# A change to a kernel

A Trainium2 kernel in raw Bass. Each change is traced through the code before it is run; then its result is given, and at the end why.

## The inputs

From the reference program:

~~~python
D_MODEL = 1024
BATCH = 1
SEQ = 2048
DEPTH = 2
CHUNK = 64
EPS = 1e-6
NEG_INF = -1e30
S5_WIDTH = D_MODEL // 2
S5_GROUP = 16
S5_GROUPS = S5_WIDTH // S5_GROUP
S5_STATE = 64
S5_DT_MIN = 1e-3
S5_DT_MAX = 1e-1
SWA_HEAD_DIM = 64
SWA_HEADS = (D_MODEL // 2) // SWA_HEAD_DIM
SWA_KV_HEADS = 2
SWA_GROUP = SWA_HEADS // SWA_KV_HEADS
SWA_WIDTH = SWA_HEADS * SWA_HEAD_DIM
SWA_KV_WIDTH = SWA_KV_HEADS * SWA_HEAD_DIM
SWA_WINDOW = 128
WIN_CHUNKS = SWA_WINDOW // CHUNK
KEY_BLOCK = WIN_CHUNKS * CHUNK
T5_BUCKETS = 32
T5_MAX_DIST = SWA_WINDOW
EVEN_IN = 2 * S5_WIDTH + 2 * SWA_WIDTH + 2 * SWA_KV_WIDTH
EVEN_MIX = S5_WIDTH + SWA_WIDTH
GLA_HEADS = 4
GLA_DK = D_MODEL // 8
GLA_DV = D_MODEL // 4
GLA_K_WIDTH = GLA_HEADS * GLA_DK
GLA_V_WIDTH = GLA_HEADS * GLA_DV
GLA_GATE_RANK = 16
GLA_TAU = 16.0
ODD_IN = 2 * GLA_K_WIDTH + 2 * GLA_V_WIDTH + GLA_GATE_RANK
ODD_MIX = GLA_V_WIDTH
N_EVEN = (DEPTH + 1) // 2
N_ODD = DEPTH // 2
~~~

The reference program's inputs, by name, type and shape:

~~~text
x: float32 [1, 2048, 1024]
norm_w: float32 [2, 1024]
final_norm: float32 [1024]
rel_bias_table: float32 [32, 8]
ev_w_in: float32 [1, 1024, 2304]
ev_w_out: float32 [1, 1024, 1024]
s5_lam_re: float32 [1, 32, 64]
s5_lam_im: float32 [1, 32, 64]
s5_log_dt: float32 [1, 32]
s5_b_re: float32 [1, 32, 64, 16]
s5_b_im: float32 [1, 32, 64, 16]
s5_c_re: float32 [1, 32, 16, 64]
s5_c_im: float32 [1, 32, 16, 64]
s5_d: float32 [1, 512]
s5_w_glu: float32 [1, 512, 512]
s5_b_glu: float32 [1, 512]
swa_sinks: float32 [1, 8]
od_w_in: float32 [1, 1024, 3088]
od_w_out: float32 [1, 1024, 1024]
gla_w_a2: float32 [1, 16, 512]
gla_b_a: float32 [1, 512]
gla_norm: float32 [1, 1024]
~~~

## The kernel

This version passes the check below. Parts that the changes do not touch are left out, as marked.

~~~python
import math
from contextlib import ExitStack
import numpy as np
import concourse.bass as bass
from concourse import mybir
F32 = mybir.dt.float32
F32R = mybir.dt.float32r
ALU = mybir.AluOpType
ACT = mybir.ActivationFunctionType
AX_X = mybir.AxisListType.X
ds = bass.ds
LN_EXP = "natural_log_exp_and_others"
EXP_TANH = "exp_and_others"
P = 128
SEQ = 2048
# ... lines 16 to 22 left out
GRP = 16
NGRP = S5_W // GRP
ST = 64
TS = P // GRP
NC = SEQ // TS
# ... lines 28 to 63 left out
class Chain:
    def __init__(self, eng, sem):
        self.eng, self.sem, self.base, self.n, self.i, self.per = eng, sem, 0, 0, None, 0
    def value(self, k):
        return self.base + k if self.i is None else self.base + self.i * self.per + k
    def link(self, op):
        self.n += 1
        op.then_inc(self.sem, 1)
        self.eng.wait_ge(self.sem, self.value(self.n))
# ... lines 73 to 76 left out
        self.base, self.n, self.i, self.per = self.base + self.n, 0, i, per
# ... lines 78 to 81 left out
    def leave(self, count):
        self.base, self.n, self.i = self.base + count * self.per, 0, None
class Core:
# ... lines 85 to 98 left out
    def sems(self, name, n):
        return [self.sem(f"{name}{i}") for i in range(n)]
class Gate:
    def __init__(self, nc, c, base, ht_hi_at, ht_lo_at):
        at = lambda name, off, shape, dt=F32: nc.alloc_sbuf_tensor_at("glu_" + name, shape, dt, offset=base + int(off * 1024))
# ... lines 104 to 110 left out
        self.g_in, self.ga_in, self.att_in = c.sems("glu_g_in", 3), c.sems("glu_ga_in", NB), c.sems("glu_att_in", NB)
# ... lines 112 to 116 left out
cols = lambda b: slice(b * BLK, (b + 1) * BLK)
by_step = lambda ap: ap.rearrange("p (c s) -> p s c", s=TS)
in_steps = lambda ap: ap.rearrange("p (s c) -> p s c", s=TS)
# ... lines 120 to 132 left out
def by_state(a):
# ... lines 134 to 136 left out
    dt = np.broadcast_to(a["s5_log_dt"], (ST, NGRP))
    dt = np.concatenate([twice(dt), pairs(dt)], axis=1)
    skip = np.zeros((P, 48), np.float32)
    skip[0:GRP, 0:NGRP] = a["s5_d"].reshape(NGRP, GRP).T
# ... lines 141 to 151 left out
def even_layer(nc, prm, scr, ht_hi, ht_lo, cst, base, glu):
# ... lines 153 to 162 left out
    NQ = NGRP // 2
    TB = 16
    S_IN, S_OUT = (lambda s: 40 + 3 * s), (lambda s: 43 + 3 * s)
    A0 = 38
    LOAD_W = {8 * (g - 1) - 2 * (g in (9, 17)): g for g in range(3, N_GRP)}
    SPLIT_W = {8 * (g - 1) + 4 - 4 * (g in (9, 17)): g for g in range(3, N_GRP)}
    NCH = SEQ // CHUNK
# ... lines 170 to 175 stand in the diff
        if g == G_K:
            return scr["k_pad"][:, CHUNK + b * BLK:CHUNK + (b + 1) * BLK]
        if g == G_V:
            return scr["v_pad"][:, CHUNK + b * BLK:CHUNK + (b + 1) * BLK]
        if g < G_GA:
# ... lines 181 to 183 left out
    with ExitStack() as ctx:
        c = Core(nc, ctx, "ev_")
        K1 = 1024
        at = lambda name, off, shape, dt=F32: nc.alloc_sbuf_tensor_at("ev_" + name, shape, dt, offset=base + int(off * K1))
# ... lines 188 to 198 left out
        A = 28
        tab = at("s5_tables", A, [P, 2, 3 * P])
        cs = at("s5_cos_sin", A + 3, [P, 2, 2, NC])
        ut = at("s5_u", A + 7, [P, 2, NC])
        v_sw, v_rot = at("s5_v_swapped", A + 10, [P, NC]), at("s5_v_turned", A + 11, [P, NC])
        z, z_sw = at("s5_z", A + 12, [P, NC]), at("s5_z_swapped", A + 13, [P, NC])
        pz = at("s5_pz", A + 14, [P, NC + 1])
        e = at("s5_gelu", A + 15.25, [P, NC])
        go = at("s5_out", A + 16.25, [P, 2, NC])
# ... lines 208 to 215 stand in the diff
        bx0, bx1 = at("s5_bbar0", B + 6.25, [P, NGRP, GRP]), at("s5_bbar1", B + 8.25, [P, NGRP, GRP])
        sc_all = at("s5_of_group", B + 10.25, [P, 16, 48])
        sc = {n: sc_all[:, k] for k, n in enumerate(("dt", "lre", "lim", "d", "a", "th", "k", "r", "cos", "sin", "t1", "t2",
                                                     "wr", "wi"))}
        prod = at("s5_products", B + 13.25, [P, 4, 128])
# ... lines 221 to 234 stand in the diff
        vk = at("at_v_by_key", B + 8.5, [P, 2, P])
        bias = at("at_bias", B + 9.5, [P, 4, KEYS])
        s = at("at_scores", B + 11.5, [P, 2, 4, KEYS])
        pt = at("at_probs_turned", B + 15.5, [P, 4, P])
        o = at("at_out", B + 17.5, [P, 2, 4, 2 * CHUNK])
        th = at("gate_tanh", B + 21.5, [P, BLK])
        small = at("at_small", B + 23.5, [P, 13, 4])
# ... lines 242 to 244 left out
        table, oneh, dvec = (at("at_table", 46.75, [BUCKETS, HEADS]), at("at_onehot", A + 16.25, [BUCKETS, NREL]),
                             at("at_by_distance", A + 17.25, [HEADS, NREL]))
# ... lines 247 to 251 left out
        ps_vin = bank[0][:, 0:NC]
        ps_y = bank[0][:, NC:2 * NC]
        ps_bt = bank[2][:, 0:2 * P].rearrange("p (k t) -> p k t", k=2)
        ps_k = bank[3][0:GRP, 0:2 * P].rearrange("p (k t) -> p k t", k=2)
# ... lines 256 to 259 left out
        x_in, w_in, u_stored, stored = c.sems("x_in", XB), c.sem("w_in"), c.sems("u_stored", 2), c.sems("stored", 4)
        (made, nrow_in, ssq_done, var_done, rstd_done, xn_done, turned, hi_done, lo_done, w_hi_done, w_ready, acc_full,
         acc_free, th_done) = (c.sem(n) for n in (
            "made", "nrow_in", "ssq_done", "var_done", "rstd_done", "xn_done", "turned", "hi_done", "lo_done", "w_hi_done",
            "w_ready", "acc_full", "acc_free", "th_done"))
        (chain, pchain, prm_in, bc_in, exp_dt, a_ready, exp_r, th_ready, trig, y_ready,
         bx_ready, zero_in, bp_ready, b_turned, bm_ready, bst, cp_ready, k_done, ker_copied, ker_ready, cqst,
         cs_made) = (c.sem("s5_" + n) for n in (
# ... lines 268 to 274 stand in the diff
            "v_done", "v_swapped", "z_ready", "z_swapped", "pz_ready", "y_done", "squared", "arg_ready", "tanh_done", "g_ready"))
        g_st = c.sems("s5_g_st", 2)
        (set_in, dist_in, dist_ready, dist_sb, dist_out, bias_in, achain, s_done, m_ready, e_done, r_ready, p_ready, p_turned,
         pt_ready, v_turned, v_ready, o_done, o_read) = (c.sem("at_" + n) for n in (
            "set_in", "dist_in", "dist_ready", "dist_sb", "dist_out", "bias_in", "chain", "s_done", "m_ready", "e_done",
            "r_ready", "p_ready", "p_turned", "pt_ready", "v_turned", "v_ready", "o_done", "o_read"))
        at_in, o_st = c.sems("at_in", 2), c.sems("at_o_st", 2)
# ... lines 282 to 288 stand in the diff
                def load_x(t):
                    if t >= XB:
                        sp.wait_ge(turned, 2 * (t - XB) + 2)
                    sp.dma_start(xt[:, t % XB], prm["x"][t * P:(t + 1) * P, :]).then_inc(x_in[t % XB], 16)
# ... lines 293 to 296 left out
                def store_acc(n):
                    g, b = accs[n]
                    if g < G_K:
                        sp.wait_ge(acc_free, n + 1)
                        if b % 2 == 1:
                            h = half_of(g, b)
                            sp.dma_start(u_steps[g * P:(g + 1) * P, :, (b - 1) * GLU_C:(b + 1) * GLU_C],
                                         ustage[:, h].rearrange("p (s c) -> p s c", s=TS)).then_inc(u_stored[h], 16)
                    else:
                        sp.wait_ge(acc_free, n + 1)
                        sp.dma_start(target(g, b), stage[:, n % 4]).then_inc(stored[n % 4], 16)
                def store_bm(q):
                    dst = scr["tab"][2 * q:2 * q + 2].rearrange("g p c -> p g c")
                    sp.wait_ge(bm_ready, q + 1)
# ... lines 311 to 318 stand in the diff
                        sp.dma_start(scr["toep"][2 * q + j][:, :, AHEAD:STRIDE],
                                     ker[:, 2 * (q % 2) + j].unsqueeze(1).broadcast_to([GRP, TS, P])).then_inc(toep_st[q % 2], 16)
# ... lines 321 to 333 stand in the diff
                    sp.wait_ge(cqst, 16 * (i // 2 + 1))
                    q = i // 2
                    sp.wait_ge(toep_st[q % 2], 32 * (q // 2 + 1))
                    sp.wait_ge(zero_in, 16)
                    sp.dma_start(tab[:, j, 0:2 * P], scr["tab"][i]).then_inc(ld[j], 16)
                    shifted = scr["toep"][i].rearrange("i k c -> i (k c)")[:, AHEAD:AHEAD + TS * (STRIDE - GRP)]
                    sp.dma_start(tab[:, j, 2 * P:3 * P], shifted.rearrange("i (k c) -> k i c", k=TS)[:, :, 0:P]).then_inc(ld[j], 16)
                    sp.dma_start(cs[:, j].rearrange("p k c -> p (k c)"),
                                 scr["cs"][i].rearrange("st k c -> st (k c)").unsqueeze(0).broadcast_to([2, ST, 2 * NC])
                                 ).then_inc(ld[j], 16)
                    sp.dma_start(ut[:, j], u_steps[i * GRP:(i + 1) * GRP].rearrange("i s c -> s i c")).then_inc(ld[j], 16)
                def store_g(i):
                    sp.wait_ge(g_ready, i + 1)
                    sp.dma_start(g_steps[i * GRP:(i + 1) * GRP].rearrange("i s c -> s i c"), go[:, i % 2]
                                 ).then_inc(g_st[i % 2], 16)
                def store_zeros():
                    sp.wait_ge(zero_made, 1)
                    sp.dma_start(scr["toep"].rearrange("g i k c -> (g i k) c").rearrange("(p m) c -> p m c", p=P)[:, :, 0:AHEAD],
                                 zeros[:, 0:AHEAD].unsqueeze(1).broadcast_to([P, NGRP, AHEAD])).then_inc(zero_in, 16)
# ... lines 353 to 358 left out
                def set_attention():
                    sp.wait_ge(bst, TAB_ALL)
                    sp.wait_ge(cqst, TAB_ALL)
                    for k in range(2):
                        sp.wait_ge(toep_st[k], TOEP_ALL)
                    with nc.allow_non_contiguous_dma(reason="small parameters"):
                        sk = prm["swa_sinks"].rearrange("o (kv pair jp) -> o jp kv pair", kv=2, jp=2)
                        for jp in range(2):
                            for kv in range(2):
                                sp.dma_start(sink[jp * CHUNK:(jp + 1) * CHUNK, 2 * kv:2 * kv + 2],
                                             sk[0:1, jp, kv, :].broadcast_to([CHUNK, 2])).then_inc(set_in, 16)
                def spread_distances():
                    sp.wait_ge(dist_sb, 1)
                    sp.dma_start(scr["dist"].rearrange("(h q m) -> h q m", h=HEADS, q=CHUNK),
                                 dvec[:].unsqueeze(1).broadcast_to([HEADS, CHUNK, NREL])).then_inc(dist_out, 16)
# ... lines 374 to 413 left out
                def load_g(b):
                    for k in range(2):
                        sp.wait_ge(g_st[k], 16 * (NGRP // 2))
# ... lines 417 to 420 left out
                sp.dma_start(cst["ident"][:], prm["ident"]).then_inc(ident_in, 16)
                load_w(0)
                sp.dma_start(nrow[:], prm["norm_w"][0].rearrange("(o d) -> o d", o=1).broadcast_to([P, D])).then_inc(nrow_in, 16)
# ... lines 424 to 436 left out
                for p in range(12, p_end):
# ... lines 438 to 459 left out
                    if p == TB + 2 * NQ + 5:
# ... lines 461 to 463 left out
                    if p == TB + 5:
                        spread_distances()
                    if p == TB + 2 * NQ + 13:
# ... lines 467 to 489 left out
                for k in range(2):
                    sp.wait_ge(g_st[k], 16 * (NGRP // 2))
                    sp.wait_ge(o_st[k], 16 * (NT // 2))
            @block.gpsimd
            def _(pool):
# ... lines 495 to 499 left out
                def inverse(t):
                    pool.wait_ge(ssq_done, t + 1)
                    g.tensor_tensor(var[:, t:t + 1], ssq[:, t:t + 1], eps, ALU.add).then_inc(var_done, 1)
                    pool.wait_ge(var_done, t + 1)
                    g.tensor_tensor(rstd[:, t:t + 1], var[:, t:t + 1], half, ALU.pow).then_inc(rstd_done, 1)
                def cmul(out, a, b, n):
# ... lines 506 to 509 left out
                    ch.link(g.tensor_tensor(t[3], a[1], b[0], ALU.mult))
                    ch.mark(g.tensor_tensor(out[0], t[0], t[1], ALU.subtract))
                    ch.link(g.tensor_tensor(out[1], t[2], t[3], ALU.add))
                def powers(tr, ti, count):
                    one = lambda t, n: t[:, :, n:n + 1]
                    n = 1
                    while n < count:
                        w = (one(tr, n).broadcast_to([P, 16, n]), one(ti, n).broadcast_to([P, 16, n]))
                        cmul((tr[:, :, n + 1:2 * n + 1], ti[:, :, n + 1:2 * n + 1]), (tr[:, :, 1:n + 1], ti[:, :, 1:n + 1]), w, n)
                        n *= 2
                        yield
                def turns():
                    pair = lambda n: sc_all[:, n, 32:48].unsqueeze(2)
                    names = ("dt", "lre", "lim", "d", "a", "th", "k", "r", "cos", "sin", "t1", "t2", "wr", "wi")
# ... lines 524 to 526 left out
                    a, b = (col("cos"), col("sin")), (col("t1"), col("t2"))
                    for step in range(3):
                        dst = (one(fine_r, 1), one(fine_i, 1)) if step == 2 else b
                        cmul(dst, a, a, 1)
                        a, b = b, a
                        yield
                    for tr, ti in ((fine_r, fine_i), (crs_r, crs_i)):
                        ch.mark(g.memset(tr[:, :, 0], 1.0))
                        ch.link(g.memset(ti[:, :, 0], 0.0))
                    yield from powers(fine_r, fine_i, 16)
                    cm = lambda o_, i_: g.tensor_tensor(o_, i_, one(fine_r, 0), ALU.mult)
                    ch.mark(cm(one(crs_r, 1), one(fine_r, 16)))
                    ch.link(cm(one(crs_i, 1), one(fine_i, 16)))
                    yield
                    yield from powers(crs_r, crs_i, 8)
                    cmul((crs_r[:, :, 9:16], crs_i[:, :, 9:16]), (crs_r[:, :, 1:8], crs_i[:, :, 1:8]),
                         (one(crs_r, 8).broadcast_to([P, 16, 7]), one(crs_i, 8).broadcast_to([P, 16, 7])), 7)
                    yield
                def cos_sin(r):
                    shape = [P, 2, 16, 16]
                    q = slice(2 * r, 2 * r + 2)
                    if r == 0:
# ... lines 549 to 560 stand in the diff
                    ch.link(g.tensor_tensor(cos, cos, tmp, ALU.subtract))
                    ch.link(g.tensor_tensor(tmp, ci, fr, ALU.mult))
                    g.tensor_tensor(sin, sin, tmp, ALU.add).then_inc(cs_made, 1)
                rest = turns()
                for t in range(NT):
# ... lines 566 to 578 left out
            def _(act):
# ... lines 580 to 582 left out
                def load_bc():
                    act.dma_start(y01[:].rearrange("p k g i -> p k (g i)"), prm["s5_c"]).then_inc(bc_in, 16)
                    for to, src in ((b0, prm["s5_b"][0]), (bx1, prm["s5_b"][1])):
# ... lines 586 to 596 left out
                def split(g):
                    act.wait_ge(w_in, 16 * (g + 1))
                    if g >= 2:
                        act.wait_ge(acc_full, last_of[g - 2] + 1)
                    a.copy(w_hi[g % 2][:], w_raw[:]).then_inc(w_hi_done, 1)
                def evacuate(n):
                    g, b = accs[n]
                    act.wait_ge(acc_full, n + 1)
                    if g < G_K:
# ... lines 606 to 610 left out
                        out = ustage[:, h].rearrange("p (s c) -> p c s", s=TS)[:, b % 2 * GLU_C:(b % 2 + 1) * GLU_C, :]
                        a.copy(out, acc[n % 3][:].rearrange("p (c s) -> p c s", s=TS)).then_inc(acc_free, 1)
# ... lines 613 to 622 left out
                def exp_group_step():
                    act.wait_ge(prm_in, 16)
                    a.activation(sc["dt"], sc["dt"], ACT.Exp).then_inc(exp_dt, 1)
                def exp_decay():
                    act.wait_ge(a_ready, 1)
                    a.activation(sc["r"], sc["a"], ACT.Exp).then_inc(exp_r, 1)
                    a.activation(r8[:], sc["a"], ACT.Exp, scale=float(TS)).then_inc(exp_r, 1)
                def sines():
                    act.wait_ge(th_ready, 1)
                    a.activation(sc["sin"], sc["th"], ACT.Sin).then_inc(trig, 1)
                    a.activation(sc["cos"], sc["t1"], ACT.Sin).then_inc(trig, 1)
                    a.preload_act_table_set(EXP_TANH)
                def copy_bm(q):
                    act.wait_ge(b_turned, q + 1)
                    if q:
                        act.wait_ge(bst, 16 * q)
                    a.copy(bm[:], ps_bt).then_inc(bm_ready, 1)
                def copy_ker(q):
                    act.wait_ge(k_done, q + 1)
                    if q >= 2:
                        act.wait_ge(toep_st[q % 2], 32 * (q // 2))
                    a.copy(ker[:, 2 * (q % 2):2 * (q % 2) + 2], ps_k).then_inc(ker_copied, 1)
# ... lines 645 to 656 left out
                def gelu_square(i):
                    act.wait_ge(y_done, i + 1)
                    act.wait_ge(v_done, min(i + 2, NGRP))
# ... lines 660 to 753 left out
            def _(dve):
# ... lines 755 to 757 left out
                tt = lambda o_, a, b, op: ch.link(d.tensor_tensor(o_, a, b, op))
                ts = lambda o_, a, x, y, q, r=ALU.bypass: ch.link(d.tensor_scalar(o_, a, x, y, q, r))
# ... lines 760 to 765 left out
                def lower(t):
                    for h in range(2):
                        dve.wait_ge(hi_done, 2 * t + h + 1)
                        sl = (slice(None), slice(4 * h, 4 * h + 4), slice(t * P, (t + 1) * P))
                        d.tensor_tensor(ht_lo[sl], x_pt[2 * (t % 2) + h], ht_hi.ap().bitcast(F32)[sl],
                                        ALU.subtract).then_inc(lo_done, 1)
                def cmul(out, a, b, n):
                    t = [prod[:, k, 0:NGRP * n].rearrange("p (g m) -> p g m", m=n) for k in range(4)]
# ... lines 774 to 776 left out
                    ch.link(d.tensor_tensor(t[3], a[1], b[0], ALU.mult))
                    ch.mark(d.tensor_tensor(out[0], t[0], t[1], ALU.subtract))
                    ch.link(d.tensor_tensor(out[1], t[2], t[3], ALU.add))
                def set_up():
                    f = sc
                    dve.wait_ge(prm_in, 16)
                    ts(f["lre"], f["lre"], -1e-4, None, ALU.min)
                    yield
# ... lines 785 to 789 left out
                    ts(f["k"], f["th"], 1.0 / (2.0 * math.pi), big, ALU.mult, ALU.add)
                    ts(f["k"], f["k"], -big, None, ALU.add)
                    yield
                    for part in two_pi_parts():
                        ch.link(d.scalar_tensor_tensor(f["th"], f["k"], -part, f["th"], ALU.mult, ALU.add))
                    top = 3.1415925
                    ts(f["th"], f["th"], top, -top, ALU.min, ALU.max)
                    ts(f["t1"], f["th"], math.pi / 2, None, ALU.add)
                    ts(f["t2"], f["t1"], math.pi, -2.0 * math.pi, ALU.is_gt, ALU.mult)
                    tt(f["t1"], f["t1"], f["t2"], ALU.add)
                    ts(f["t1"], f["t1"], top, -top, ALU.min, ALU.max)
                    dve.sem_inc(th_ready, 1)
                    yield
                    g = slice(0, NGRP)
# ... lines 804 to 806 left out
                    tt(w["wr"], w["wr"], w["wi"], ALU.add)
                    ch.link(d.reciprocal(w["k"], w["wr"]))
                    yield
                    yield
# ... lines 811 to 815 left out
                    ch.mark(d.tensor_tensor(pr[:, :, 1], w["r"], w["cos"], ALU.mult))
                    tt(pi[:, :, 1], w["r"], w["sin"], ALU.mult)
                    yield
                    n = 1
                    while n < TS:
                        m = (pr[:, :, n:n + 1].broadcast_to([P, NGRP, n]), pi[:, :, n:n + 1].broadcast_to([P, NGRP, n]))
                        cmul((pr[:, :, n + 1:2 * n + 1], pi[:, :, n + 1:2 * n + 1]), (pr[:, :, 1:n + 1], pi[:, :, 1:n + 1]), m, n)
                        n *= 2
                        yield
                    t1, t2 = prod[:, 0, 0:NGRP], prod[:, 1, 0:NGRP]
                    ts(w["a"], pr[:, :, 1], -1.0, None, ALU.add)
                    ch.mark(d.tensor_tensor(t1, w["a"], w["lre"], ALU.mult))
                    tt(t2, pi[:, :, 1], w["lim"], ALU.mult)
                    tt(t1, t1, t2, ALU.add)
                    tt(w["wr"], t1, w["k"], ALU.mult)
                    yield
                    ch.mark(d.tensor_tensor(t1, pi[:, :, 1], w["lre"], ALU.mult))
                    tt(t2, w["a"], w["lim"], ALU.mult)
# ... lines 834 to 839 stand in the diff
                    wr, wi = (w[n].unsqueeze(2).broadcast_to(full) for n in ("wr", "wi"))
                    ch.mark(d.tensor_tensor(bx0[:], b0[:], wr, ALU.mult))
                    tt(bt[:], bx1[:], wi, ALU.mult)
                    yield
                    tt(bx0[:], bx0[:], bt[:], ALU.add)
                    ch.mark(d.tensor_tensor(bt[:], b0[:], wi, ALU.mult))
                    tt(bx1[:], bx1[:], wr, ALU.mult)
                    yield
# ... lines 848 to 886 stand in the diff
                def silu(n):
                    r = silu_of(n)
                    dve.wait_ge(th_done, r + 1)
                    dve.wait_ge(stored[n % 4], 16 * (n // 4 - 4))
                    d.scalar_tensor_tensor(stage[:, n % 4], th[:], 1.0, acc[n % 3][:], ALU.add, ALU.mult).then_inc(acc_free, 1)
                def scan(i):
                    j = i % 2
                    cos, sin = cs[:, j, 0], cs[:, j, 1]
                    dve.wait_ge(v_swapped, 2 * i + 2)
                    ch.mark(d.tensor_tensor(v_rot[:], ps_vin, cos, ALU.mult))
                    tt(v_sw[:], v_sw[:], sin, ALU.mult)
                    tt(v_rot[:], v_rot[:], v_sw[:], ALU.add)
                    d.tensor_tensor_scan(z[:], r8[:, i:i + 1].broadcast_to([P, NC]), v_rot[:], 0.0, ALU.mult,
                                         ALU.add).then_inc(z_ready, 1)
                def turn_back(i):
                    j = i % 2
                    cos, sin = cs[:, j, 0], cs[:, j, 1]
# ... lines 904 to 906 left out
                    ch.mark(d.tensor_tensor(pz[:, 1:], z[:], cos, ALU.mult))
                    tt(z_sw[:], z_sw[:], sin, ALU.mult)
                    d.tensor_tensor(pz[:, 1:], pz[:, 1:], z_sw[:], ALU.add).then_inc(pz_ready, 1)
                def gelu_arg(i):
                    dve.wait_ge(squared, i + 1)
                    d.scalar_tensor_tensor(e[:], e[:], 1.0, ps_y, ALU.add, ALU.mult).then_inc(arg_ready, 1)
                def gelu_out(i):
# ... lines 914 to 918 left out
                    d.scalar_tensor_tensor(go[:, i % 2], e[:], 1.0, ps_y, ALU.add, ALU.mult).then_inc(g_ready, 1)
# ... lines 920 to 922 left out
                def maxima(n):
# ... lines 924 to 930 left out
                    ach.link(d.scalar_tensor_tensor(by_kv(s[:, b]), pair_of_banks[:, :, 0:2 * KEYS], DH ** -0.5, by_kv(bias[:]), ALU.mult, ALU.add))
                    if n == 0:
                        ach.link(d.memset(s[:, b, :, 0:CHUNK], -1e30))
                    ach.link(d.tensor_reduce(mx[:, b], s[:, b], AX_X, ALU.max))
                    ach.link(d.tensor_tensor(mx[:, b], mx[:, b], sink, ALU.max))
                    ach.mark(d.tensor_tensor(sd[:, b], sink, mx[:, b], ALU.subtract))
                    ach.link(d.tensor_scalar(mmx[:, b], mx[:, b], -1.0, None, ALU.mult))
                    dve.sem_inc(m_ready, 1)
                def sums(n):
                    b = n % 2
                    dve.wait_ge(e_done, 2 * n + 2)
                    ach.link(d.tensor_tensor(sm[:, b], sm[:, b], es[:, b], ALU.add))
# ... lines 943 to 952 left out
                split(0)
# ... lines 954 to 956 left out
                for t in range(NT):
# ... lines 958 to 960 left out
                    if t == 0:
                        split(1)
# ... lines 963 to 967 left out
                for p in range(12, p_end):
                    n = p // 2
                    i = stream_at(p, S_OUT(0) + 2)
                    if i is not None:
                        gelu_out(i)
                    i = stream_at(p, S_OUT(0) + 1)
                    if i is not None:
# ... lines 975 to 978 left out
                    if c_ is not None:
                        sums(c_)
                    c_ = chunk_at(p, 2 * A0 + 4)
                    if c_ is not None:
                        take(c_)
                    c_ = chunk_at(p, 2 * A0)
                    if c_ is not None:
                        maxima(c_)
                    if p == 15:
# ... lines 988 to 1005 stand in the diff
                        turn_back(i)
                    i = stream_at(p, S_IN(0))
                    if i is not None:
                        scan(i)
                    if p == TB + 3:
# ... lines 1011 to 1023 left out
            def _(pe):
                ident = cst["ident"]
                def turn_x(t):
# ... lines 1027 to 1029 left out
                    for h in range(2):
                        for k in range(4):
                            m = pe.transpose(x_pt[2 * (t % 2) + h][:, k], xt[:, t % XB, (4 * h + k) * P:(4 * h + k + 1) * P], ident[:])
                        m.then_inc(turned, 1)
                def products(n, k0):
                    g, b = accs[n]
                    t = slice(b * BLK, (b + 1) * BLK)
                    j = g % 2
                    for k in range(k0, k0 + KT // 2):
                        for r, (w, h) in enumerate(((w_hi, ht_hi), (w_lo, ht_hi), (w_hi, ht_lo))):
                            mm = pe.matmul(acc[n % 3][:], w[j][:, k, :], h[:, k, t], start=(k == 0 and r == 0),
# ... lines 1041 to 1058 stand in the diff
                    j = i % 2
                    pe.wait_ge(ld[j], 64 * (i // 2 + 1))
                    if i:
                        pe.wait_ge(z_ready, i)
                    pe.matmul(ps_vin, tab[:, j, 0:P], ut[:, j], start=True, stop=True).then_inc(v_done, 1)
                def outputs(i):
# ... lines 1065 to 1069 left out
                    pe.matmul(ps_y, tab[:, j, P:2 * P], pz[:, 0:NC], start=False, stop=True).then_inc(y_done, 1)
# ... lines 1071 to 1073 left out
                def scores(n):
# ... lines 1075 to 1081 left out
                    for pr in range(2):
                        for kv in range(2):
                            dims = slice(kv * DH, (kv + 1) * DH)
# ... lines 1085 to 1087 left out
                def turn_v(n):
# ... lines 1089 to 1093 left out
                    pe.transpose(ps_v, vt[:, u % 2, k * CHUNK:k * CHUNK + P], ident[:]).then_inc(v_turned, 1)
                def turn_p(n):
# ... lines 1096 to 1098 left out
                    for k in range(4):
                        m = pe.transpose(ps_p[:, k], s[:, n % 2, k], ident[:])
# ... lines 1101 to 1110 left out
                pe.wait_ge(ident_in, 16)
                for t in range(5):
                    turn_x(t)
                for p in range(p_end):
# ... lines 1115 to 1129 left out
                    q = batch_at(p, TB + 1)
                    if q is not None:
                        turn_b(q)
                    q = batch_at(p, TB + 2)
                    if q is not None:
                        taps(q)
                    i = stream_at(p, S_OUT(0))
                    if i is not None:
                        outputs(i)
                    i = stream_at(p, S_IN(0))
                    if i is not None:
                        inputs(i)
                    if p == TB + 2:
                        distances()
                    c_ = chunk_at(p, 2 * A0 + 4)
                    if c_ is not None:
# ... lines 1146 to 1155 left out
def gates_output_odd(nc, prm, scr, out, ht_hi, ht_lo, ht_hi_at, ht_lo_at, cst, base, glu):
# ... lines 1157 to 1178 left out
    with ExitStack() as ctx:
        c = Core(nc, ctx, "odd_")
        K1 = 1024
        at = lambda name, off, shape, dt=F32: nc.alloc_sbuf_tensor_at("odd_" + name, shape, dt, offset=base + int(off * K1))
# ... lines 1183 to 1232 left out
        w_in, stored, la_stored = c.sems("w_in", 2), c.sems("stored", 4), c.sems("la_stored", 2)
        x_in, gl_stored = c.sems("gl_x_in", 2), c.sems("gl_stored", 2)
# ... lines 1235 to 1242 left out
        wo_in = c.sems("wo_in", KT)
        g_in, ga_in, att_in, gg_done, am_done = glu.g_in, glu.ga_in, glu.att_in, glu.gg_done, glu.am_done
        g_hi_done, g_lo_done, wg_lo_done, half_b = glu.g_hi_done, glu.g_lo_done, glu.w_lo_done, glu.half_b
        xo_in, x1_stored, mid_in, low_in = c.sems("xo_in", 2), c.sems("x1_stored", 2), c.sem("mid_prm_in"), c.sem("low_in")
# ... lines 1247 to 1252 left out
        wf_in, mix_in, xf_in, f_stored = c.sems("wf_in", KT), c.sems("mf_in", 2), c.sems("xf_in", 2), c.sems("f_stored", 2)
# ... lines 1254 to 1267 left out
        with nc.Block() as block:
            @block.sync
            def _(sp):
# ... lines 1271 to 1389 left out
                for n in range(n_slots):
# ... lines 1391 to 1411 left out
                    if n == 95:
                        load_xf(0)
                        load_xf(1)
                        sp.dma_start(fn, prm["final_norm"].rearrange("(o d) -> o d", o=1).broadcast_to([P, D])).then_inc(fn_in, 16)
# ... lines 1416 to 1433 left out
            def _(pool):
# ... lines 1435 to 1449 left out
                def inverse_out(m):
                    j = m % 2
                    pool.wait_ge(osq_done, m + 1)
                    g.tensor_tensor(ovar[:, j:j + 1], oss[:, j:j + 1], eps, ALU.add).then_inc(ovar_done, 1)
# ... lines 1454 to 1478 left out
                def inverse(m):
                    j = m % 2
                    pool.wait_ge(ss_done, m + 1)
                    g.tensor_tensor(var[:, j:j + 1], ss[:, j:j + 1], eps, ALU.add).then_inc(var_done, 1)
# ... lines 1483 to 1490 left out
                for t in range(NT):
                    j = t % 2
                    pool.wait_ge(f_sq, t + 1)
                    g.tensor_tensor(fvar[:, j:j + 1], fss[:, j:j + 1], eps, ALU.add).then_inc(f_var, 1)
# ... lines 1495 to 1497 left out
            def _(act):
# ... lines 1499 to 1569 left out
                def split(g):
                    act.wait_ge(w_in[g % 2], 16 * ((g + 1) // 2))
                    if g >= 3:
                        act.wait_ge(acc_full, last_of[g - 2] + 1)
                    s.copy(w_hi[g % 2][:], w_raw[:, g % 2]).then_inc(w_hi_done, 1)
# ... lines 1575 to 1656 left out
            def _(dve):
                v = nc.vector
                def split(g):
                    dve.wait_ge(w_hi_done, g)
                    v.tensor_tensor(w_lo[g % 2][:], w_raw[:, g % 2], w_hi[g % 2].ap().bitcast(F32),
                                    ALU.subtract).then_inc(w_ready, 1)
# ... lines 1663 to 1678 left out
                def gate_min(k):
# ... lines 1680 to 1683 left out
                    v.tensor_scalar(gm[:, j], ps_z[h], ga_b[:, h:h + 1], 0.0, ALU.add, ALU.min).then_inc(m_done, 1)
# ... lines 1685 to 1689 left out
                def cumulate(i):
# ... lines 1691 to 1693 left out
                    v.tensor_tensor_scan(cum[:], reset[:], x4[:, i % 2, 2], 0.0, ALU.mult, ALU.add).then_inc(cum_done, 1)
# ... lines 1695 to 1711 left out
                def advance(m):
# ... lines 1713 to 1718 left out
                    else:
                        dve.wait_ge(s_parts, 4 * (i + 1))
                        dve.wait_ge(state_ready, m)
                        v.scalar_tensor_tensor(state[:], state[:], dec[:, i % 2, m % 2:m % 2 + 1], ps_s[m % 2],
                                               ALU.mult, ALU.add).then_inc(state_ready, 1)
# ... lines 1724 to 1735 left out
                def mixed(i):
# ... lines 1737 to 1740 left out
                    v.scalar_tensor_tensor(t, t, 1.0, raw_lo[:, q, cols(b)], ALU.add, ALU.mult).then_inc(mixf_done, 1)
# ... lines 1742 to 1755 left out
                def residual(m):
# ... lines 1757 to 1759 left out
                    for q in range(2):
                        half_row = slice(q * BLK, (q + 1) * BLK)
                        v.tensor_tensor(xo[j][:, half_row], out_acc[2 * j + q][:], xo[j][:, half_row], ALU.add).then_inc(x1_done, 1)
# ... lines 1763 to 1853 left out
                for t in range(NT):
                    j = t % 2
                    dve.wait_ge(xf_in[j], 16 * (t // 2 + 1))
                    for q in range(2):
                        dve.wait_ge(f_full, 2 * t + q + 1)
                        part = slice(q * BLK, (q + 1) * BLK)
                        v.tensor_tensor(xt[:, j, part], facc[2 * j + q], xt[:, j, part], ALU.add).then_inc(x_done, 1)
# ... lines 1861 to 1866 left out
            def _(pe):
                ident = cst["ident"]
# ... lines 1869 to 1942 left out
                def first(m):
# ... lines 1944 to 1956 left out
                    pe.transpose(ps_kv[:, 2], x4[:, s, 4, t], ident[:]).then_inc(kv_done, 1)
# ... lines 1958 to 1973 left out
                def third(m):
# ... lines 1975 to 1979 left out
                    pe.transpose(ps_t[:, 1], on[:, j, P:DV], ident[:]).then_inc(t_done, 1)
# ... lines 1981 to 2022 left out
def hybrid_trunk(nc, prm, out):
# ... lines 2024 to 2035 left out
    with ExitStack() as ctx:
        c = Core(nc, ctx)
        cst = {"ident": c.sb("const_ident", [P, P])}
# ... lines 2039 to 2043 left out
        base = -(-nc.sbuf_base // 32) * 32
# ... lines 2045 to 2069 left out
~~~

## The check

Each version is built for the chip and then run in the instruction-level simulator with its race detector on. The run must end, and the outputs must be finite and agree with the reference within bounds. A version can fail by a data race, a semaphore race, a deadlock, NaN or inf, wrong values, a read of memory that it has not written, or a refusal by the build. The simulator fills memory that was never written with NaN and refuses most reads of bytes that still belong to an earlier tile.

## Change 1, to the kernel above

~~~diff
--- before.py
+++ after.py
@@ -170,6 +170,7 @@
     p_end = 2 * n_acc + 4
     stream_at = lambda p, base: (p - base) // 3 if (p - base) % 3 == 0 and 0 <= (p - base) // 3 < NGRP else None
     batch_at = lambda p, base: (p - base) // 2 if (p - base) % 2 == 0 and 0 <= (p - base) // 2 < NQ else None
+    fours_at = lambda p, base: (p - base) // 4 if (p - base) % 4 == 0 and 0 <= (p - base) // 4 < NQ // 2 else None
     chunk_at = lambda p, base: (p - base) // 2 if (p - base) % 2 == 0 and 0 <= (p - base) // 2 < NCH else None
     def target(g, b):
         t = slice(b * BLK, (b + 1) * BLK)
@@ -208,8 +209,8 @@
         xt = at("x_tile", A, [P, XB, D])
         nrow = at("norm_rows", A + 12, [P, D])
         junk = at("x_squares", A + 16, [P, D], mybir.dt.bfloat16)
-        cst_ = at("s5_cs_made", A, [P, 2, 2, 2, NC])
-        cst_t = at("s5_cs_tmp", A + 8, [P, 2, NC])
+        cst_ = [at(f"s5_cs_made{j}", A + 4 * j, [P, 2, 2, NC]) for j in range(3)]
+        cst_t = at("s5_cs_tmp", A + 12, [P, 2, NC])
         B = 47.25
         pw_r, pw_i = at("s5_pow_r", B, [P, NGRP, TS + 1]), at("s5_pow_i", B + 1.125, [P, NGRP, TS + 1])
         y01 = at("s5_cT", B + 2.25, [P, 2, NGRP, GRP])
@@ -221,14 +222,14 @@
         pprod = at("s5_turn_products", B + 15.25, [P, 4, 128])
         fine_r, fine_i = at("s5_fine_r", B + 17.25, [P, 16, 17]), at("s5_fine_i", B + 18.3125, [P, 16, 17])
         crs_r, crs_i = at("s5_coarse_r", B + 19.375, [P, 16, 16]), at("s5_coarse_i", B + 20.375, [P, 16, 16])
-        b0 = at("s5_b0", B + 23.5, [P, NGRP, GRP])
-        bt = at("s5_b_tmp", B + 25.5, [P, NGRP, GRP])
-        bp = at("s5_bpow", B + 21.5, [P, 2, TS, GRP])
-        bpt = at("s5_pow_tmp", B + 22.5, [P, 2, TS + 1, GRP])
-        cp = at("s5_cpow", B + 23.625, [P, 2, TS + 1, GRP])
-        bm = at("s5_bmat", B + 25.75, [P, 2, P])
-        ker = at("s5_kernel", B + 27.75, [GRP, 4, P])
-        dia = at("s5_skip", B + 29.75, [GRP, 2, GRP])
+        b0 = at("s5_b0", B + 21.5, [P, NGRP, GRP])
+        bt = at("s5_b_tmp", B + 23.5, [P, NGRP, GRP])
+        bp = at("s5_bpow", B + 21.5, [P, 4, TS, GRP])
+        bpt = at("s5_pow_tmp", B + 23.5, [P, 4, TS + 1, GRP])
+        cp = at("s5_cpow", B + 25.75, [P, 4, TS + 1, GRP])
+        bm = at("s5_bmat", B + 30, [P, 2, P])
+        ker = at("s5_kernel", B + 13.25, [GRP, 4, P])
+        dia = at("s5_skip", 76, [GRP, NGRP, GRP])
         W = 2 * CHUNK + CHUNK
         qt = at("at_q", B, [P, 2, 2, 4, CHUNK])
         kt, vt = at("at_keys", B + 4, [P, 2, W]), at("at_v", B + 7, [P, 2, W])
@@ -268,7 +269,7 @@
             "chain", "pchain", "prm_in", "bc_in", "exp_dt", "a_ready", "exp_r", "th_ready", "trig",
             "y_ready", "bx_ready", "zero_in", "bp_ready", "b_turned", "bm_ready", "bst", "cp_ready",
             "k_done", "ker_copied", "ker_ready", "cqst", "cs_made"))
-        cs_st, toep_st = c.sems("s5_cs_st", 2), c.sems("s5_toep_st", 2)
+        cs_st, toep_st = c.sems("s5_cs_st", 3), c.sems("s5_toep_st", 2)
         ld, zero_made = c.sems("s5_ld", 2), c.sem("s5_zero_made")
         ident_in, pad_in = c.sem("ident_in"), c.sem("pad_in")
         (v_done, v_swapped, z_ready, z_swapped, pz_ready, y_done, squared, arg_ready, tanh_done, g_ready) = (c.sem("s5_" + n) for n in (
@@ -282,7 +283,7 @@
         steps = lambda ap: ap.rearrange("g p t -> (g p) t").rearrange("d (s c) -> d s c", s=TS)
         u_steps, g_steps = steps(scr["u"]), scr["g"].rearrange("d (s c) -> d s c", s=TS)
         silu_of = lambda n: n - N_GATE0
-        CS_ALL, TAB_ALL, TOEP_ALL = 16 * 8, 16 * NQ, 32 * (NQ // 2)
+        TAB_ALL, TOEP_ALL = 16 * NQ, 32 * (NQ // 2)
         with nc.Block() as block:
             @block.sync
             def _(sp):
@@ -311,8 +312,8 @@
                     sp.dma_start(dst[:, :, 0:P], bm[:]).then_inc(bst, 16)
                 def store_cp(q):
                     dst = scr["tab"][2 * q:2 * q + 2].rearrange("g p c -> p g c")
-                    sp.wait_ge(cp_ready, q + 1)
-                    sp.dma_start(dst[:, :, P:2 * P], cp[:, :, 1:, :].rearrange("p g s i -> p g (s i)")).then_inc(cqst, 16)
+                    sp.wait_ge(cp_ready, q // 2 + 1)
+                    sp.dma_start(dst[:, :, P:2 * P], cp[:, 2 * (q % 2):2 * (q % 2) + 2, 1:, :].rearrange("p g s i -> p g (s i)")).then_inc(cqst, 16)
                 def store_toep(q):
                     sp.wait_ge(ker_ready, q + 1)
                     for j in range(2):
@@ -321,13 +322,14 @@
                 def store_cs(r):
                     sp.wait_ge(cs_made, r + 1)
                     dst = scr["cs"][4 * r:4 * r + 4].rearrange("(q two) st k c -> (two st) q (k c)", two=2)
-                    sp.dma_start(dst, cst_[:, r % 2].rearrange("p q k c -> p q (k c)")).then_inc(cs_st[r % 2], 16)
+                    sp.dma_start(dst, cst_[r % 3][:].rearrange("p q k c -> p q (k c)")).then_inc(cs_st[r % 3], 16)
                 def load_stream(i):
                     j = i % 2
                     if i == 0:
                         for k in range(2):
                             sp.wait_ge(u_stored[k], 64)
-                            sp.wait_ge(cs_st[k], CS_ALL // 2)
+                        for k in range(3):
+                            sp.wait_ge(cs_st[k], 16 * len(range(k, 8, 3)))
                     if i >= 2:
                         sp.wait_ge(y_done, i - 1)
                     sp.wait_ge(bst, 16 * (i // 2 + 1))
@@ -549,12 +551,12 @@
                         pool.wait_ge(turned, 2 * NT)
                     else:
                         pool.wait_ge(cs_made, r)
-                    if r >= 2:
-                        pool.wait_ge(cs_st[r % 2], 16 * (r // 2))
+                    if r >= 3:
+                        pool.wait_ge(cs_st[r % 3], 16 * (r // 3))
                     fr, fi = (t[:, q, 0:16].unsqueeze(2).broadcast_to(shape) for t in (fine_r, fine_i))
                     cr, ci = (t[:, q].unsqueeze(3).broadcast_to(shape) for t in (crs_r, crs_i))
                     split = lambda ap: ap.rearrange("p g (a b) -> p g a b", a=16)
-                    cos, sin, tmp = split(cst_[:, r % 2, :, 0]), split(cst_[:, r % 2, :, 1]), split(cst_t[:])
+                    cos, sin, tmp = split(cst_[r % 3][:, :, 0]), split(cst_[r % 3][:, :, 1]), split(cst_t[:])
                     ch.mark(g.tensor_tensor(cos, cr, fr, ALU.mult))
                     ch.link(g.tensor_tensor(tmp, ci, fi, ALU.mult))
                     ch.mark(g.tensor_tensor(sin, cr, fi, ALU.mult))
@@ -834,6 +836,11 @@
                     tt(t1, t1, t2, ALU.subtract)
                     tt(w["wi"], t1, w["k"], ALU.mult)
                     yield
+                    sh = [GRP, NGRP, GRP]
+                    dve.wait_ge(ident_in, 16)
+                    ch.link(d.tensor_tensor(dia[:], cst["ident"][0:GRP, 0:GRP].unsqueeze(1).broadcast_to(sh),
+                                            f["d"][0:GRP, 0:NGRP].unsqueeze(2).broadcast_to(sh), ALU.mult))
+                    yield
                     dve.wait_ge(bc_in, 48)
                     ts(bx1[0:ST], bx1[0:ST], -1.0, None, ALU.mult)
                     full = [P, NGRP, GRP]
@@ -848,39 +855,34 @@
                     tt(bx1[:], bx1[:], bt[:], ALU.subtract)
                     dve.sem_inc(bx_ready, 1)
                     yield
-                def powers_of_b(q):
-                    g = slice(2 * q, 2 * q + 2)
-                    sh = [P, 2, TS, GRP]
-                    if q:
-                        dve.wait_ge(b_turned, q)
-                        dve.wait_ge(cp_ready, q)
+                def powers_of_b(m):
+                    g = slice(4 * m, 4 * m + 4)
+                    sh = [P, 4, TS, GRP]
+                    if m:
+                        dve.wait_ge(b_turned, 2 * m)
+                        dve.wait_ge(cp_ready, m)
                     back = lambda t: t[:, g, TS - 1::-1].unsqueeze(3).broadcast_to(sh)
                     ch.mark(d.tensor_tensor(bp[:], back(pw_r), bx0[:, g].unsqueeze(2).broadcast_to(sh), ALU.mult))
                     tt(bpt[:, :, 0:TS], back(pw_i), bx1[:, g].unsqueeze(2).broadcast_to(sh), ALU.mult)
                     d.tensor_tensor(bp[:], bp[:], bpt[:, :, 0:TS], ALU.add).then_inc(bp_ready, 1)
-                def powers_of_c(q):
-                    g = slice(2 * q, 2 * q + 2)
-                    dve.wait_ge(bp_ready, q + 1)
-                    if q:
-                        dve.wait_ge(cqst, 16 * q)
-                        dve.wait_ge(k_done, q)
+                def powers_of_c(m):
+                    g = slice(4 * m, 4 * m + 4)
+                    dve.wait_ge(bp_ready, m + 1)
+                    if m:
+                        dve.wait_ge(cqst, 32 * m)
+                        dve.wait_ge(k_done, 2 * m)
                     else:
                         dve.wait_ge(y_ready, 2)
-                    sh = [P, 2, TS + 1, GRP]
+                    sh = [P, 4, TS + 1, GRP]
                     pw = lambda t: t[:, g].unsqueeze(3).broadcast_to(sh)
                     yy = lambda k: y01[:, k, g].unsqueeze(2).broadcast_to(sh)
                     ch.mark(d.tensor_tensor(cp[:], pw(pw_r), yy(0), ALU.mult))
                     tt(bpt[:], pw(pw_i), yy(1), ALU.mult)
                     d.tensor_tensor(cp[:], cp[:], bpt[:], ALU.add).then_inc(cp_ready, 1)
                 def skip(q):
-                    k = ker[:, 2 * (q % 2):2 * (q % 2) + 2, 0:GRP]
-                    sh = [GRP, 2, GRP]
-                    if q:
-                        dve.wait_ge(ker_ready, q)
-                    ch.link(d.tensor_tensor(dia[:], cst["ident"][0:GRP, 0:GRP].unsqueeze(1).broadcast_to(sh),
-                                            sc["d"][0:GRP, 2 * q:2 * q + 2].unsqueeze(2).broadcast_to(sh), ALU.mult))
                     dve.wait_ge(ker_copied, q + 1)
-                    d.tensor_tensor(k, k, dia[:], ALU.add).then_inc(ker_ready, 1)
+                    d.tensor_tensor(ker[:, 2 * (q % 2):2 * (q % 2) + 2, 0:GRP], ps_k[:, :, 0:GRP], dia[:, 2 * q:2 * q + 2],
+                                    ALU.add).then_inc(ker_ready, 1)
                 def split(g):
                     dve.wait_ge(w_hi_done, g + 1)
                     d.tensor_tensor(w_lo[g % 2][:], w_raw[:], w_hi[g % 2].ap().bitcast(F32), ALU.subtract).then_inc(w_ready, 1)
@@ -988,18 +990,18 @@
                         split(2)
                     if p - 1 in SPLIT_W:
                         split(SPLIT_W[p - 1])
-                    q = batch_at(p, TB)
-                    if q is not None:
-                        powers_of_b(q)
-                    q = batch_at(p, TB + 1)
-                    if q is not None:
-                        powers_of_c(q)
+                    m = fours_at(p, TB)
+                    if m is not None:
+                        powers_of_b(m)
+                    m = fours_at(p, TB + 1)
+                    if m is not None:
+                        powers_of_c(m)
                     q = batch_at(p, TB + 3)
                     if q is not None:
                         skip(q)
                     if p == S_IN(0) - 3:
-                        for k in range(2):
-                            dve.wait_ge(cs_st[k], CS_ALL // 2)
+                        for k in range(3):
+                            dve.wait_ge(cs_st[k], 16 * len(range(k, 8, 3)))
                         ch.link(d.memset(pz[:], 0.0))
                     i = stream_at(p, S_IN(0) + 1)
                     if i is not None:
@@ -1041,18 +1043,18 @@
                                            stop=(k == KT - 1 and r == 2))
                     return mm
                 def turn_b(q):
-                    pe.wait_ge(bp_ready, q + 1)
+                    pe.wait_ge(bp_ready, q // 2 + 1)
                     if q:
                         pe.wait_ge(bm_ready, q)
                     for k in range(2):
-                        m = pe.transpose(ps_bt[:, k], bp[:, k].rearrange("p s i -> p (s i)"), ident[:])
+                        m = pe.transpose(ps_bt[:, k], bp[:, 2 * (q % 2) + k].rearrange("p s i -> p (s i)"), ident[:])
                     m.then_inc(b_turned, 1)
                 def taps(q):
-                    pe.wait_ge(cp_ready, q + 1)
+                    pe.wait_ge(cp_ready, q // 2 + 1)
                     if q:
-                        pe.wait_ge(ker_copied, q)
+                        pe.wait_ge(ker_ready, q)
                     for k in range(2):
-                        m = pe.matmul(ps_k[:, k], bx0[:, 2 * q + k], cp[:, k, 0:TS, :].rearrange("p s i -> p (s i)"),
+                        m = pe.matmul(ps_k[:, k], bx0[:, 2 * q + k], cp[:, 2 * (q % 2) + k, 0:TS, :].rearrange("p s i -> p (s i)"),
                                       start=True, stop=True)
                     m.then_inc(k_done, 1)
                 def inputs(i):
~~~

### Trace

1. The diff in order.
 - `fours_at`: new stepper, one batch of four groups every 4 slots, NQ//2 = 8 batches.
 - `cst_`: three buffers at A, A+4, A+8; `cst_t` moves to A+12.
 - B area: `b0`, `bt`, `bp`, `bpt`, `cp`, `bm`, `ker` and `dia` change place or shape.
 - `cs_st`: 3 semaphores; `CS_ALL` goes.
 - `store_cp`, `store_cs`, `load_stream`: new slices, slots and counts.
 - `cos_sin`: ring of three.
 - `set_up`: builds all of `dia` once.
 - `powers_of_b/c`: four groups at a time; `skip` reads `ps_k` and the prebuilt `dia`.
 - DVE schedule: `fours_at`, and the `cs_st` wait before the `pz` memset.
 - `turn_b`, `taps`: halves of `bp` and `cp`; `taps` waits `ker_ready`.

2. Sizes: S5 width is 512, so NGRP = 32, NQ = 16, TS = 8, NC = 256. Each `cst_` is 2·2·256·4 = 4 KiB: A..A+4, A+4..A+8, A+8..A+12. `cst_t` is 2 KiB: A+12..A+14, over `nrow` (A+12..A+16) and later under `z` and `z_sw`. Can Pool write `cst_t` while `nrow` is read? For r = 0, `pool.wait_ge(turned, 2 * NT)` comes first; every x tile has been transposed by then, so normalisation is past. Later, `z` and `v_sw` follow `ld`, which SP issues only after every `cs_st`. The last `tmp` read carries `cs_made`, which gates the last store. This closes.

3. Ring counts: `len(range(k, 8, 3))` is 3, 3, 2, total 8 stores. r = 3 waits `cs_st[0]` for 16, r = 5 `cs_st[2]` for 16, r = 6 `cs_st[0]` for 32, r = 7 `cs_st[1]` for 32. Each names the preceding use of that slot, and a slot's next store cannot be issued before its refill. Counts agree.

4. Batch handshakes.
 - `powers_of_b(m)` waits `b_turned` 2m: for m = 1, 2, after turn_b(0) and turn_b(1), which read both halves of `bp`. For m = 7, 14.
 - `turn_b(q)` waits `bp_ready` q//2+1: q = 0, 1 → 1; q = 15 → 8.
 - `powers_of_c(m)` waits `cqst` 32m (two stores per batch) and `k_done` 2m. m = 7: 224 and 14; total 256 = TAB_ALL.
 - Is there a cycle? DVE slot TB+4 needs turn_b(1), in PE slot TB+3, which needs `bm_ready` 1 from ACT. Slot TB+5 needs taps(1), in PE slot TB+4, which needs `ker_ready` 1 from skip(0) in DVE slot TB+3. All lie earlier, so none shows.

5. `ker` at B+13.25..B+15.25 is exactly `prod`. The last `prod` use is the t1/t2 work in `set_up`, before `bx_ready`, on the same DVE queue and chain as `cp_ready`; the first `copy_ker` follows `k_done` and so `cp_ready`. Closed. `skip` reads `ps_k` after `ker_copied`, so ACT's read of that bank is over, and `taps` holds PE until `ker_ready`. No bank conflict there. One PSUM input plus one SBUF input is legal on VectorE.

6. The rest of the B area, in KiB with B = 47.25.
 - `bp`: 4·8·16·4 = 2048 B, B+21.5..B+23.5, over `b0`; `b0`'s last read precedes on the DVE chain.
 - `bpt`: 4·9·16·4 = 2304 B, B+23.5..B+25.75, over `bt`, likewise finished.
 - `cp`: 2304 B, B+25.75..B+28 = 75.25.
 - `bm`: 2·128·4 = 1024 B at B+30 = 77.25..78.25.
 - `dia`: `at("s5_skip", 76, [GRP, NGRP, GRP])`. The 76 has no B in it. Per partition 32·16·4 = 2048 B: 76..78.
 Do `dia` and `bm` meet? They share 77.25..78, on partitions 0..15. Both go through the same `at`, with the same base.

7. Which groups are hit? Each group of `dia` takes 64 B. 77.25 − 76 = 1280 B, and 1280/64 = 20. Groups 20..31 lie under the first 768 B of `bm`. `skip(q)` reads groups 2q and 2q+1, so q = 10..15 read overlapped bytes.

8. Lifetimes. `dia` is written once, in `set_up`, before `bx_ready`. `copy_bm(q)`: `a.copy(bm[:], ps_bt).then_inc(bm_ready, 1)` writes all 128 partitions for every q from 0, after `b_turned`. Nothing rewrites `dia`. When skip(10) runs, groups 20 and 21 hold a piece of a B matrix row, not d times the identity. skip(0)..skip(9) read groups 0..19 intact. So the direct term is wrong for 12 of 32 groups on every schedule. The bytes are finite, so no NaN.

9. Is the overlap also unordered? skip(10), DVE slot TB+23, waits `ker_copied` 11 only. copy_bm(11) waits `b_turned` 12 and `bst` 176. turn_b(11), PE slot TB+23, waits `bp_ready` 6 (DVE slot TB+20) and `bm_ready` 11; before it taps(10) waited `ker_ready` 10, which is skip(9). None of these waits on skip(10). The first PE wait on `ker_ready` 11 in these lines is taps(11), slot TB+24, after turn_b(11). So ACT's write of `bm` for q = 11 and DVE's read in skip(10) have no order between them in the printed lines, the one on 768 B that include groups 20 and 21. skip(11) against copy_bm(12) is the same: turn_b(12) needs `bp_ready` 7 from DVE slot TB+24, while skip(11) is in slot TB+25. The ACT slot order is left out; a copy_bm placed behind the copy_ker that follows taps(11) could give an order by chance.

10. Other new operand: `dia` is built from `ident` after `ident_in` 16 and from `f["d"]` after `prm_in`; both are written. `store_cp` slices `2 * (q % 2)` match the halves that `taps` reads.

11. Weighing. The ring, the batch counts and the aliases of `ker`, `bp` and `bpt` hold. `bm` lies on the tail of `dia`. The values are spoilt on every schedule, and in the printed lines ACT's overwrite and DVE's read are also unordered. A race detector active during the run should report that pair before any output is compared, so a data race is the likelier first failure, with wrong values as the alternative should the hidden ACT order settle the pair.

Verdict before the run: it fails with a data race (chance of passing: 4 in 100).

### Result

The version read memory that it had not written, or went out of bounds.

~~~text
RuntimeError: Attempt to read data for sbuf tensor ev_s5_skip_115 (id: 76) accessed memory that's potentially conflicting with
  - ev_s5_bmat_113 (line 188, 
~~~

## Trying a fix

Steps 6 to 8 found this: the refused read is of `ev_s5_skip_115` (`dia`, 76..78 KiB), and `ev_s5_bmat_113` (`bm`) is named as the conflict, where the message is cut. The repair must give `dia` 2 KiB clear of `bm`; B+28..B+30 lies exactly between `cp` and `bm`.

~~~diff
--- before.py
+++ after.py
@@ -230,5 +230,5 @@
         bm = at("s5_bmat", B + 30, [P, 2, P])
         ker = at("s5_kernel", B + 13.25, [GRP, 4, P])
-        dia = at("s5_skip", 76, [GRP, NGRP, GRP])
+        dia = at("s5_skip", B + 28, [GRP, NGRP, GRP])
         W = 2 * CHUNK + CHUNK
         qt = at("at_q", B, [P, 2, 2, 4, CHUNK])
~~~

With B = 47.25, `dia` takes 75.25..77.25: `cp` ends where it starts and `bm` starts where it ends, so `copy_bm` no longer touches it and no order between ACT and `skip` is needed. Most of this range was the old `ker`, so a long-lived tensor there is unlikely. The risk is a left-out tensor still in use when `set_up` writes `dia`, or a second fault behind the first; both weigh little. Chance of passing: 86 in 100.

The patched version passed the check.

The run confirms that `dia` at B+28 gets through the check; the patched version was not run on a chip. The patch cures the overlap by address and gives up no overlap of work or part of the change. "no order between ACT and `skip` is needed" holds for `bm` only: `skip` still needs `dve.wait_ge(ker_copied, q + 1)`. That no left-out tensor needed this range was a guess, which the pass supports.

## Why change 1 failed

The deciding rule is the stated check: most reads of bytes that now belong to another tile are refused, and this one was. skip(10) is likely the refused read, as the first to touch shared bytes; the message gives no trip number.

In the first kernel `dia` was 128 B at B+29.75, clear of `bm` at B+25.75, and rebuilt in every `skip`.

A chip would be harmed, by the code's own addresses: 12 of 32 groups would get a skip term made of B-matrix bytes (not run).

The trace in hindsight. Steps 6 to 8 found the overlap and its arithmetic. Step 11 went wrong: "A race detector active during the run should report that pair before any output is compared". It weighed only a race against wrong values and never asked what the simulator does with a read of overwritten bytes, although the check says that it refuses most such reads.

The printed waits show that such a read comes on every schedule. turn_b(10) waits `bm_ready` 10, taps(10) follows on the same engine, and skip(10) waits `ker_copied` 11. So copies 0 to 9 into `bm` are finished before skip(10) reads. That needs no race.

Step 8's "The bytes are finite, so no NaN" is right, but jumped over the same refusal. Step 9's race, skip(10) against copy_bm(11), follows from the printed lines up to the hidden order on ACT and on SP, whose store of `bm` copy_bm(11) also awaits through `bst` 176; the failing run did not report it. In the patched version the two touch no common bytes, so that race is gone too. The slots and counts of steps 3, 4, 7 and 9 hold.

To carry over. When a table built per use becomes one built once, compute its byte range against every buffer written between the build and its last read, especially where one offset is absolute and its neighbours are relative to another base. If an ordered write has already replaced the bytes, weigh the refused read beside a race.
